# A change to a kernel

A Trainium2 kernel in raw Bass. Each change is traced through the code before it is run; then its result is given, and at the end why.

## The inputs

From the reference program:

~~~python
D_MODEL = 2048
BATCH = 1
SEQ = 256
DEPTH = 1
DEC_BATCH = 8
DEC_SEQ = 4
PAST_LEN = 2048
PAGE_SIZE = 128
HEAD_DIM = 128
N_HEADS_A = 8
N_HEADS_B = 8
N_KV_B = 2
HPG = N_HEADS_B // N_KV_B
D_A = N_HEADS_A * HEAD_DIM
D_B = N_HEADS_B * HEAD_DIM
D_KV_B = N_KV_B * HEAD_DIM
ROPE_DIM = HEAD_DIM // 4
ROPE_THETA = 500000.0
SB_QBLOCK = 128
CMP_LEN = 32
CMP_STRIDE = 16
SLC_BLOCK = 64
N_SELECT = 16
WINDOW = 512
NSA_QBLOCK = 32
WIN_QBLOCK = 128
FORCE_SCORE = 1.0e4
PEER_HEADS = 8
PEER_NKEYS = 128
PEER_N = PEER_NKEYS * PEER_NKEYS
PEER_QDIM = 256
PEER_TOPK = 16
PEER_TBLOCK = 128
ALPHA = (2 * DEPTH) ** 0.25
BETA = (8 * DEPTH) ** -0.25
LN_EPS = 1e-5
IN_SIZES = (D_A, D_A, D_A, D_B, D_KV_B, D_KV_B, D_KV_B, D_KV_B, D_KV_B, D_KV_B, 3 * N_HEADS_B)
VALUE_PARTS = (2, 5, 7, 9)
IN_COLS = 3 * D_A + D_B + 6 * D_KV_B + 3 * N_HEADS_B
kernel_name = "sb_nsa_peer_hybrid_step"
~~~

The reference program's inputs, by name, type and shape:

~~~text
x_prompt: float32 [1, 256, 2048]
x_sample: float32 [8, 4, 2048]
cache_a: float32 [1, 160, 128, 2, 8, 128]
cache_nsa: float32 [1, 160, 128, 4, 2, 128]
state_win: float32 [1, 8, 512, 2, 2, 128]
page_table: int32 [8, 16]
w_in: float32 [1, 2048, 5656]
cmp_pe_k: float32 [1, 32, 128]
cmp_w1_k: float32 [1, 32, 128, 128]
cmp_w2_k: float32 [1, 128, 128]
cmp_pe_v: float32 [1, 32, 128]
cmp_w1_v: float32 [1, 32, 128, 128]
cmp_w2_v: float32 [1, 128, 128]
w_out: float32 [1, 2048, 2048]
ln1_g: float32 [1, 2048]
ln1_b: float32 [1, 2048]
peer_w_query: float32 [1, 2048, 2048]
peer_sub_keys: float32 [1, 2, 128, 128]
peer_u: float32 [1, 16384, 2048]
peer_v: float32 [1, 16384, 2048]
ln2_g: float32 [1, 2048]
ln2_b: float32 [1, 2048]
~~~

## The kernel

This version passes the check below. Parts that the changes do not touch are left out, as marked.

~~~python
from contextlib import ExitStack, contextmanager
import numpy as np
import concourse.bass as bass
from concourse import mybir
F32 = mybir.dt.float32
U32 = mybir.dt.uint32
I32 = mybir.dt.int32
ALU = mybir.AluOpType
ACT = mybir.ActivationFunctionType
AX = mybir.AxisListType
P = 128
DM = 2048
KT = DM // P
NPROMPT = 256
NB, NT = 8, 4
NSMP = NB * NT
# ... lines 17 to 19 left out
NH = 8
NG, HPG = 2, 4
ROPE = 32
SEL_BLOCK, NSEL, NTOP = 64, 33, 16
WIN = 512
NCP = (NPROMPT - 32) // 16 + 1
NCS = (PAST + NT - 32) // 16 + 1
# ... lines 27 to 29 left out
ROWS_1 = NSMP * (GROUPS_1 - 4)
TOK_1 = P + ROWS_1
# ... lines 32 to 40 left out
ALPHA = 2.0 ** 0.25
# ... lines 42 to 46 left out
QA, KA, VA, QB, KC, VC, KS, VS, KW, VW = 0, 8, 16, 24, 32, 34, 36, 38, 40, 42
# ... lines 48 to 53 left out
CONST_COLS = {"ident": 128, "ones": 128, "new_add": 64, "win_add": 4, "cmp_slc": 33, "group": 128, "lower": NSEL * NSEL,
# ... lines 55 to 57 left out
CONST_AT = {}
# ... lines 59 to 63 left out
def constants():
# ... lines 65 to 99 left out
    lo, hi = np.maximum(i * 16, j * SEL_BLOCK), np.minimum(i * 16 + 32, (j + 1) * SEL_BLOCK)
    put("cmp_slc", (np.maximum(hi - lo, 0) / 16).astype(np.float32))
# ... lines 102 to 104 left out
    put("fold", (p[:, None] % NSMP == np.arange(NSMP)[None, :]).astype(np.float32))
# ... lines 106 to 121 left out
UNIT_OUT = {11 + 3 * u: u for u in range(8)}
UNIT_TURN = {14: 0, 16: 1, 18: 2, 21: 3, 24: 4, 27: 5, 30: 6, 33: 7}
SWAP_AT = {STEP[m] + 2: n for n, m in enumerate(ROPED)}
# ... lines 125 to 131 stand in the diff
TAPS = {taps_tick(kv, i) + piece: (kv, i, piece) for kv in range(2) for i in range(2 * NB) for piece in range(2)}
def item_ticks(after):
    return {taps_tick(kv, i) + 1 + after: (kv, i) for kv in range(2) for i in range(2 * NB)}
# ... lines 135 to 155 left out
QUERY_AT = 146
REPLICATE = {32 * (g - 1) + 20 + 2 * q: (g, q) for g in range(2, NGRP) if g != GROUPS_1 + 1 for q in range(4)}
REPLICATE.update({32 * GROUPS_1 + q: (GROUPS_1 + 1, q) for q in range(4)})
# ... lines 159 to 181 left out
class Items:
    def __init__(self, slots):
        self.slot, self.full, self.used, self.room = {}, {}, {}, {}
# ... lines 185 to 191 left out
        self.used[key] = self.n
# ... lines 193 to 224 left out
class Chain:
# ... lines 226 to 232 left out
    def do(self, ins):
        ins.then_inc(self.sem, 1)
        self.n += 1
        self.eng.wait_ge(self.sem, self.value())
    def tell(self, ins, sem, value):
        ins.then_inc(sem, 1)
        self.eng.wait_ge(sem, value)
# ... lines 240 to 248 left out
AT_CONST = 0
AT_SMALL = 2880
AT_H = AT_SMALL + 1344
AT_PROJ = AT_H + 3 * DM
# ... lines 253 to 258 left out
def hybrid_step(nc, dram, outs):
    stream, later_items = Stream(), Background()
    with ExitStack() as ctx:
# ... lines 262 to 264 left out
        bank = [ctx.enter_context(nc.psum_tensor(f"bank{i}", [P, 512], F32)) for i in range(8)]
        def words(at, *shape):
            n = int(np.prod(shape))
            v = sb[:, at:at + n]
            if len(shape) == 1:
                return v
            names = " ".join("abcd"[:len(shape)])
            return v.rearrange(f"p ({names}) -> p {names}", **{"abcd"[i]: s for i, s in enumerate(shape)})
        const = {k: words(AT_CONST + a, CONST_COLS[k]) for k, a in CONST_AT.items()}
# ... lines 274 to 294 left out
        sub_keys = small(2, P)
# ... lines 296 to 318 left out
        item_used = sem("item_used")
# ... lines 320 to 344 left out
        v_a = words(AT_H, 2, NH, P)
        v_b = words(AT_H + 2048, 2, 4, P)
        s_pr = [words(at, 2, 2, 2 * P) for at in (AT_H + 3072, AT_T + 6400)]
        p_pr_t = [words(at, 2, 2, 2, P) for at in (AT_H + 4096, AT_T + 7424)]
        p_prc_t = [words(AT_H + 5120 + 256 * k, 2, P) for k in range(2)]
        s_prc = [words(AT_H + 5632 + 32 * k, 2, 16) for k in range(2)]
        pr_max = [words(AT_H + 5696 + 6 * k, 6) for k in range(2)]
        pr_sum = [words(AT_H + 5708 + 6 * k, 6) for k in range(2)]
# ... lines 353 to 375 left out
        h_nat = words(AT_H, 3, DM)
        h_t = x_t
        norm = words(AT_PROJ + 2304, 2, DM)
        norm_2 = words(AT_PROJ + 2048, 2, DM)
        h_t2 = words(AT_PROJ + 2048, KT, ROWS_2)
        mix_2 = words(AT_CONST + CONST_AT["suffix"], KT, ROWS_P)
# ... lines 382 to 388 stand in the diff
            _tail[0] += int(np.prod(shape))
            return words(at, *shape)
        top_s = tail(16, 16)
# ... lines 392 to 401 left out
        u16, e16 = tail(16), tail(16)
        diag = [tail(NSMP) for _ in range(4)]
        one_hot = tail(32, 16)
# ... lines 405 to 410 stand in the diff
        assert _tail[0] <= AT_X
        kcmp_t = words(AT_PROJ, NB, NG * P)
        vcmp = words(AT_H + 4096, NB, NG * P)
# ... lines 414 to 419 left out
        above = words(AT_PROJ, NSEL, NSEL)
        ties = words(AT_PROJ + 1089, NSEL, NSEL)
        s_slc = words(AT_PROJ, 2080)
        s_win = words(AT_PROJ + 2080, 544)
        p_win_t = words(AT_PROJ + 2624, 5, P)
        p_new_t = words(AT_PROJ + 3264, P)
        o_nsa = words(AT_PROJ + 3392, NG * P)
        s_cmp = words(AT_PROJ + 3648, 2, P)
        imp = words(AT_PROJ + 3904, 2, NSEL)
        rank = words(AT_PROJ + 3970, 2, NSEL)
        p_slc_t = words(AT_PROJ + 4096, NPAGE, P)
# ... lines 431 to 434 left out
        wo_evac, ln_mu, ln_sq, ln_var, ln_sd, h_in, h_turned, h_t_in = (sem(n) for n in (
            "wo_evac", "ln_mu", "ln_sq", "ln_var", "ln_sd", "h_in", "h_turned", "h_t_in"))
        q_in, s_mm, s_in, gate_arg, gate_e, chosen = (sem(n) for n in ("q_in", "s_mm", "s_in", "gate_arg", "gate_e", "chosen"))
        u_full = [sem(f"u_full{k}") for k in range(4)]
        v_full = [sem(f"v_full{k}") for k in range(4)]
        u_used, v_used, act_arg, act_e, w_ready, diag_in, group_out, y_out = (sem(n) for n in (
            "u_used", "v_used", "act_arg", "act_e", "w_ready", "diag_in", "group_out", "y_out"))
# ... lines 442 to 445 left out
        v_fresh_in, v_again, saved = sem("v_fresh_in"), sem("v_again"), sem("saved")
        wo_first, wq_first = sem("wo_first"), sem("wq_first")
        smp_norm_in, smp_tok_in, norm2_in = sem("smp_norm_in"), sem("smp_tok_in"), sem("norm2_in")
# ... lines 449 to 464 stand in the diff
        GATES = {15: (0, 0), 30: (0, 1), 46: (0, 2), 57: (0, 3)}
# ... lines 466 to 471 stand in the diff
            if g == GROUPS_1 + 2:
                return words(AT_T + 6144, KT, P)
            return x_half[(g - 1) % 2] if g >= 2 else (h_rep0, h_rep1)[g]
        block = ctx.enter_context(nc.Block())
        @block.sync
        def _(sp):
            def room(key):
                if stream.room[key]:
                    sp.wait_ge(item_used, stream.room[key])
                return ring[stream.slot[key]], ring_full[stream.slot[key]]
# ... lines 482 to 502 left out
            for k in range(16):
                load(("wo", k), dram["w_out"][k // 4, k % 4].rearrange("p k c -> p (k c)"))
            sp.wait_ge(item_used, stream.used["av", 15, 3])
            sp.wait_ge(o_a_t, 4)
            sp.dma_start(w1_one, dram["cmp_w1"][:, 0].rearrange("p (a l) e -> p a l e", a=2)).then_inc(w1_one_in, 16)
            for k in range(16):
                load(("wq", k), dram["w_query"][k].rearrange("p k n -> p (k n)"))
# ... lines 510 to 538 left out
            for i in range(16):
                later_block(("wo", i), dram["w_out"][i // 4, i % 4].rearrange("p k c -> p (k c)"))
                if i == 3:
                    sp.wait_ge(mix_nsa, 4)
                    sp.dma_start(h_nat[0:ROWS_2, 2, :], dram["tokens"][TOK_1:T]).then_inc(smp_tok_in, 16)
                    for n in range(2):
                        sp.dma_start(smp_norm[0:ROWS_2, n, :], dram["norms"][n:n + 1, :].to_broadcast([ROWS_2, DM])).then_inc(smp_norm_in, 16)
# ... lines 546 to 548 left out
            for n in range(2):
                sp.dma_start(norm_2[:, n, :], dram["norms"][2 + n:3 + n, :].to_broadcast([P, DM])).then_inc(norm2_in, 16)
# ... lines 551 to 554 left out
            for tile, (lo, hi) in enumerate(((0, P), (P, TOK_1), (TOK_1, NPROMPT))):
                sp.wait_ge(y_ready, tile + 1)
                sp.dma_start(outs["out_y"][lo:hi, :], h_nat[0:hi - lo, tile, :]).then_inc(y_out, 16)
# ... lines 558 to 563 left out
        def _(act):
# ... lines 565 to 567 left out
            def evacuate(step):
                act.wait_ge(item_used, stream.used["w_in", ORDER[step]])
                act.activation(proj[:, ORDER[step], :], bank[step % 2][:, 0:T], ACT.Copy).then_inc(proj_evac, 1)
            def unit_out(u):
                act.wait_ge(item_used, stream.used["ak", 2 * u + 1, 3])
                if u >= 2:
                    act.wait_ge(z_turned, u - 1)
                act.activation(z_nat[u % 2], bank[4 + u % 2][:, :], ACT.Copy, scale=SCALE).then_inc(z_nat_in, 1)
# ... lines 576 to 579 left out
            def front(i):
# ... lines 581 to 583 left out
                elif i == 15:
                    act.wait_ge(pc_ab, 1)
                    act.activation(e_pc[:, 0:P], bank[6][:, 0:P], ACT.Copy).then_inc(pc_rows, 1)
# ... lines 587 to 589 left out
                elif i == 21:
                    act.wait_ge(pc_mm, 1)
                    act.activation(prompt_kcmp, bank[6][:, 0:32].rearrange("p (g n) -> p g n", g=NG), ACT.Copy).then_inc(pc_in, 1)
                    act.activation(prompt_vcmp[0:NCP], bank[7][0:NCP, 0:256].rearrange("p (g n) -> p g n", g=NG), ACT.Copy).then_inc(pc_in, 1)
                if i in UNIT_OUT:
                    unit_out(UNIT_OUT[i])
                if i == 23:
                    act.wait_ge(new_pe, 1)
                    act.activation(z_new[0:NSMP], bank[7][0:NSMP, 0:256].rearrange("p (h n) -> p h n", h=NH), ACT.Copy, scale=SCALE).then_inc(new_act, 1)
# ... lines 599 to 617 left out
            def values_out():
                for n in range(6):
                    act.wait_ge(vp_turned, n + 1)
                    dst = (v_a[:, n // 2, 4 * (n % 2):4 * (n % 2) + 4] if n < 4 else v_b[:, n - 4])
                    act.activation(dst, bank[4 + n % 4][:, :].rearrange("p (a b) -> p a b", a=4), ACT.Copy).then_inc(vp_in, 1)
# ... lines 623 to 631 left out
            def sparse_turned_in(u):
# ... lines 633 to 638 left out
                act.activation(p_prc_t[u % 2][0:NCP], cmp_bank[0:NCP, 0:256].rearrange("p (a b) -> p a b", a=2), ACT.Copy).then_inc(pb_turned_in, 1)
            def stick_in(k):
                for j in range(2):
# ... lines 642 to 644 left out
                    act.activation(z_pr[k % 3][:, j], STICK_BANKS[k][j][:, 0:3 * P], ACT.Copy, scale=SCALE).then_inc(pa_z_in, 1)
# ... lines 646 to 652 left out
            act.wait_ge(item_used, stream.used["av", 7, 3])
            for c in range(2):
                act.activation(o_a[:, 0, c], bank[6 + c][:, :], ACT.Copy).then_inc(o_a_in, 1)
# ... lines 656 to 674 left out
            act.wait_ge(item_used, stream.used["av", 15, 3])
            for c in range(2):
                act.activation(o_a[:, 1, c], bank[c][:, :], ACT.Copy).then_inc(o_a_in, 1)
            def norm_square(n, tt, c, junk):
                act.wait_ge(ln_mu, c)
                act.activation(junk[0:n], h_nat[0:n, tt, :], ACT.Square, bias=ln[0:n, 8 + tt:9 + tt],
                               accum_out=ln[0:n, 12 + tt:13 + tt]).then_inc(ln_sq, 1)
            def norm_root(n, tt, c):
                act.wait_ge(ln_var, c)
                act.activation(ln[0:n, 16 + tt:17 + tt], ln[0:n, 12 + tt:13 + tt], ACT.Sqrt).then_inc(ln_sd, 1)
            def turned_rows(tt):
                n = (P, ROWS_1)[tt]
                for c in range(4):
                    act.wait_ge(h_turned, 4 * tt + c + 1)
                    act.activation(h_t[:, 4 * c:4 * c + 4, P * tt:P * tt + n],
                                   bank[6 + c % 2][:, 0:4 * n].rearrange("p (a b) -> p a b", a=4), ACT.Copy).then_inc(h_t_in, 1)
            act.activation(ln[:, 41:42], ones[:, 0:1], ACT.Sqrt)
# ... lines 692 to 699 stand in the diff
                act.activation(b, b, ACT.Exp).then_inc(gate_e, 1)
            def gelu_exp16(r):
                act.wait_ge(act_arg, r + 1)
                act.activation(e16, u16, ACT.Exp, scale=-GELU_C).then_inc(act_e, 1)
            def replicate(g, q):
                if g == GROUPS_1 + 2:
                    act.wait_ge(later_used, later_items.n)
                elif g >= 4:
                    act.wait_ge(rep_used, g - 1)
                tile, own = place(g)
                src = h_nat[own, tile, :].rearrange("p (a b) -> p a b", a=KT)
# ... lines 711 to 742 stand in the diff
                if n >= 2:
                    act.wait_ge(cmp_turned, n - 1)
                act.activation(cmp_rows[:, n % 2], bank[(7, 3)[n % 2]][:, 0:256], ACT.Copy).then_inc(cmp_rows_in, 1)
# ... lines 746 to 760 left out
                    act.dma_start(rows[:, 256 * j:256 * j + 256], src.rearrange("a p n -> (a p) n")).then_inc(full, 16)
            def cmp_exp_of(kv, b):
                act.wait_ge(gelu_arg, NB * kv + b + 2)
# ... lines 764 to 769 stand in the diff
                for h in range(2):
                    act.activation(s_cmp[:, h, 0:NCS], bank[5 + h][:, 0:NCS], ACT.Exp, bias=soft[:, 2 + h:3 + h], scale=SCALE,
                                   accum_out=soft[:, 4 + h:5 + h]).then_inc(cmp_exp, 1)
            def pick_sums():
                act.wait_ge(cmp_sum, 1)
                act.activation(sum_cmp_t[0:NCS], bank[5][0:NCS, 0:256].rearrange("p (h n) -> p h n", h=2), ACT.Copy).then_inc(cmp_sum_in, 1)
# ... lines 776 to 780 left out
            def turned_out(h, n):
                act.wait_ge(turned, 6 * h + n + 1)
                src = bank[(5, 6, 7, 2)[n % 4]]
                if n < 4:
                    ins = act.activation(p_slc_t[:, 4 * n:4 * n + 4, :], src[:, :].rearrange("p (a b) -> p a b", a=4), ACT.Copy)
                elif n == 4:
                    ins = act.activation(p_win_t[:, 0:4, :], src[:, :].rearrange("p (a b) -> p a b", a=4), ACT.Copy)
                else:
                    act.wait_ge(padded, 1)
                    ch.do(act.activation(p_new_t[0:NSMP], src[0:NSMP, 0:P], ACT.Copy))
                    ch.do(act.activation(p_win_t[0:NSMP, 4, :], src[0:NSMP, P:2 * P], ACT.Copy))
                    ins = act.activation(p_cmp_t[0:NCS, h, :], src[0:NCS, 2 * P:3 * P], ACT.Copy)
                ins.then_inc(turned_in, 1)
            def turned_second(c):
                act.wait_ge(h_turned, 8 + c + 1)
                act.activation(h_t2[:, 4 * c:4 * c + 4, :], bank[6 + c % 2][:, 0:4 * ROWS_2].rearrange("p (a b) -> p a b", a=4), ACT.Copy
                               ).then_inc(h_t_in, 1)
            def background(t):
# ... lines 799 to 821 left out
                if d == 9:
                    norm_square(ROWS_2, 2, 3, words(AT_PROJ + 4096, DM))
                elif d == 10:
                    norm_root(ROWS_2, 2, 3)
# ... lines 826 to 828 left out
                d = t - QUERY_AT
                for m in range(2 * d - 2, 2 * d) if 1 <= d < 9 else ():
                    act.wait_ge(later_used, later_items.used["wq", m])
                    if m >= 2:
                        act.wait_ge(s_mm, 18 + m - 1)
                    act.activation(q_t[:, m % 2, 0:ROWS_2], bank[2 + m % 2][:, 0:ROWS_2], ACT.Copy).then_inc(q_in, 1)
                for m in range(2 * d - 4, 2 * d - 2) if 2 <= d < 10 else ():
                    act.wait_ge(s_mm, 18 + m + 1)
                    act.activation(s_key[2][0:ROWS_2, m, :], bank[4 + m % 2][0:ROWS_2, 0:P], ACT.Copy).then_inc(s_in, 1)
                if 240 <= t < 244:
                    c = t - 240
                    act.wait_ge(later_used, later_items.n)
                    act.activation(end_rows[32 * c:32 * c + 32], h_nat[ROWS_P:ROWS_2, 2, 512 * c:512 * c + 512], ACT.Copy).then_inc(parts_in, 1)
                if t == 260:
                    norm_square(P, 0, 4, words(AT_T, DM))
                elif t == 263:
                    norm_root(P, 0, 4)
                elif t == 269:
                    norm_square(ROWS_1, 1, 5, words(AT_T + DM, DM))
                elif t == 272:
                    norm_root(ROWS_1, 1, 5)
                elif t == 280:
                    norm_square(ROWS_P, 2, 6, words(AT_T, DM))
                elif t == 283:
                    norm_root(ROWS_P, 2, 6)
            def diagonal_of(s):
# ... lines 855 to 859 left out
                act.activation(diag[j % 4], const["fold"], ACT.Copy, scale=w16[:, r % 2, j:j + 1]).then_inc(diag_in, 1)
            for t in range(SLOTS_ALL + LAG):
                if t in GATE_EXPS:
# ... lines 863 to 871 stand in the diff
                    odd_rows(*item)
            act.activation(ln[:, 40:41], ones[:, 0:1], ACT.Sqrt)
            act.wait_ge(ln_mu, 7)
# ... lines 875 to 881 left out
        def _(pe):
            def arrived(*key):
                pe.wait_ge(ring_full[stream.slot[key]], stream.full[key])
                return ring[stream.slot[key]]
            def project(step):
                w = arrived("w_in", ORDER[step])
                pe.wait_ge(proj_evac, step + 1)
                for kt in range(KT):
                    mm = pe.matmul(bank[step % 2][:, 0:T], w[:, kt * P:(kt + 1) * P], x_t[:, kt, :],
                                   start=(kt == 0), stop=(kt == KT - 1))
                mm.then_inc(item_used, 1)
            def swap(n):
# ... lines 894 to 896 left out
                pe.matmul(bank[2][:, 0:T], const["swap"], proj[:, ROPED[n], :], start=True, stop=True).then_inc(swapped, 1)
            def gate_logits():
                pe.wait_ge(wg_in, 16)
                for kt in range(KT):
                    mm = pe.matmul(bank[7][0:24, 0:T], w_gate[:, kt, :], x_t[:, kt, :], start=(kt == 0), stop=(kt == KT - 1))
# ... lines 902 to 909 left out
            def gate_spread():
                pe.wait_ge(gate_tok, 1)
                for h in range(2):
                    mm = pe.matmul(bank[6][:, 24 * h:24 * h + 24], const["tok_row"][0:NSMP, P * h:P * h + P],
                                   smp_gate_tok[0:NSMP], start=True, stop=True, skip_group_check=True)
                mm.then_inc(gate_rows, 1)
            def bias_sum():
                pe.wait_ge(bias_part, 1)
                for kv in range(2):
                    mm = pe.matmul(bank[7][:, kv:kv + 1], pe_part[:, kv, :], ones[:, 0:1], start=True, stop=True, skip_group_check=True)
                mm.then_inc(bias_ready, 1)
            def prompt_taps():
                pe.wait_ge(pc_rows, 2)
                for l in range(16):
                    for kv in range(2):
                        for part in range(2):
# ... lines 926 to 936 left out
            def key_scores(i):
# ... lines 938 to 943 left out
                for h in range(NH):
                    for b4 in range(4):
                        mm = pe.matmul(bank[4 + u % 2][32 * b4:32 * b4 + 32, 256 * pp:256 * pp + 256], q_pad_a[:, half, b4, h],
                                       rows[b4][:, :, h, :], start=(h == 0), stop=(h == NH - 1), skip_group_check=True)
                        if h == NH - 1:
                            mm.then_inc(item_used, 1)
# ... lines 950 to 970 left out
            def sample_values(i, j):
# ... lines 972 to 979 left out
                for c in range(2):
                    for b4 in range(4):
# ... lines 982 to 985 left out
                        if j == 1 and c == 1:
                            mm.then_inc(item_used, 1)
# ... lines 988 to 1026 left out
            def prompt_values():
                pe.wait_ge(sa_arg, 8)
                pe.wait_ge(o_a_in, 2)
                for n in range(6):
                    if n >= 4:
                        pe.wait_ge(vp_in, n - 3)
                    for j in range(4):
                        kt, m = (n // 2, VA + 4 * (n % 2) + j) if n < 4 else (n - 4, (VS, VS + 1, VW, VW + 1)[j])
# ... lines 1035 to 1052 left out
            for h in range(NH):
                mm = pe.matmul(bank[3][:, NSMP * h:NSMP * h + NSMP], v_fresh[0:NSMP, h, :], z_new[0:NSMP, h, :], start=True, stop=True,
                               skip_group_check=True)
# ... lines 1056 to 1094 left out
            def stick_scores(k):
# ... lines 1096 to 1101 left out
                for j in range(2):
# ... lines 1103 to 1105 left out
                    pe.matmul(bk[:, 2 * P:3 * P], proj[:, KA + h, P:2 * P], proj[:, QA + h, P:2 * P], start=True, stop=True,
                              skip_group_check=True).then_inc(pa_z, 1)
            def stick_sums(k):
                pe.wait_ge(pa_sp, k + 1)
                for j in range(2):
# ... lines 1111 to 1114 left out
                    pe.matmul(bk[:, 2 * P:3 * P], const["suffix"], sp[:, j, 2 * P:3 * P], start=False, stop=True,
                              skip_group_check=True).then_inc(pa_g, 1)
            def stick_values(k):
                pe.wait_ge(pa_w, k + 1)
                for j in range(2):
                    bk, z = STICK_BANKS[k][j], z_pr[k % 3]
                    pe.matmul(bk[:, 0:2 * P], v_a[:, 0, 2 * k + j, :], z[:, j, 0:2 * P], start=True, stop=False, skip_group_check=True)
                    pe.matmul(bk[:, P:2 * P], v_a[:, 1, 2 * k + j, :], z[:, j, 2 * P:3 * P], start=False, stop=True,
                              skip_group_check=True).then_inc(pa_pv, 1)
# ... lines 1124 to 1165 left out
            def out_rows(k, tt):
                n, kq = k // 4, k % 4
                w = arrived("wo", k).rearrange("p (k c) -> p k c", k=4)
                parts, rows = (1, P) if tt == 0 else (PARTS_1, ROWS_1)
                for kt in range(4):
                    own = slice(rows * (kt % parts), rows * (kt % parts) + rows)
                    mm = pe.matmul(bank[3 * (n % 2) + tt][own, :], mix(4 * kq + kt)[:, P * tt:P * tt + rows], w[:, kt, :],
                                   start=(kq == 0 and kt < parts), stop=(kq == 3 and kt >= 4 - parts))
                return mm
            def turn_prompt(tt):
                n = (P, ROWS_1)[tt]
                pe.wait_ge(h_in, tt + 1)
                for c in range(4):
                    if 4 * tt + c >= 2:
                        pe.wait_ge(h_t_in, 4 * tt + c - 1)
                    for j in range(4):
# ... lines 1182 to 1235 stand in the diff
            def later_arrived(key):
                pe.wait_ge(later_full[later_items.slot[key]], later_items.full[key])
                return later_rows[later_items.slot[key]]
            def taps(kv, i, piece):
# ... lines 1240 to 1247 left out
                for l in range(8 * piece, 8 * piece + 8):
                    mm = pe.matmul(bank[(7, 3)[n % 2]][:, 0:256], rows[:, :, l], w1_one[:, :, l, :],
                                   start=(l == 0), stop=(l == 15), skip_group_check=True)
                if piece == 1:
                    mm.then_inc(later_used, 1)
            def taps_turn(kv, i):
# ... lines 1254 to 1257 left out
                for part in range(2):
                    dst = bank[2][:, 1 - part:257 - part].rearrange("p (g c) -> p g c", g=NG)[:, :, 64 * half:64 * half + 64]
                    mm = pe.matmul(dst.rearrange("p g (q j) -> p q g j", j=8), cmp_rows[:, n % 2, P * part:P * part + P],
                                   ident.rearrange("p (q g j) -> p q g j", g=NG, j=8), start=(half == 0 and part == 0), stop=(half == 1 and part == 1),
                                   skip_group_check=True)
                mm.then_inc(cmp_turned, 1)
            def second(kv, b):
# ... lines 1265 to 1270 left out
                else:
                    for g in range(NG):
                        mm = pe.matmul(bank[4][:, P * g:P * g + P], h_cmp[b % 2][:, P * g:P * g + P], cmp_w2[:, 1, :],
                                       start=True, stop=True, skip_group_check=True)
# ... lines 1275 to 1284 left out
            def pick_group():
                pe.wait_ge(cmp_p, 2)
                for h in range(2):
                    mm = pe.matmul(bank[5][0:NCS, P * h:P * h + P], s_cmp[:, h, 0:NCS], const["group"], start=True, stop=True,
                                   skip_group_check=True)
# ... lines 1290 to 1394 left out
            def turn_second(c):
# ... lines 1396 to 1399 left out
                for j in range(4):
                    kt = 4 * c + j
# ... lines 1402 to 1404 left out
            def query_of(m):
# ... lines 1406 to 1408 left out
                if m >= 2:
                    pe.wait_ge(q_in, 18 + m - 1)
# ... lines 1411 to 1413 left out
            def score_of(m):
                pe.wait_ge(q_in, 18 + m + 1)
                if m >= 2:
                    pe.wait_ge(s_in, 32 + m - 1)
                pe.matmul(bank[4 + m % 2][0:ROWS_2, 0:P], q_t[:, m % 2, 0:ROWS_2], sub_keys[:, m % 2, :], start=True, stop=True).then_inc(s_mm, 1)
            def background(t):
# ... lines 1420 to 1489 left out
            for n in range(2):
# ... lines 1491 to 1494 left out
                for c in range(4):
                    mm = pe.matmul(bank[6][32 * c:32 * c + 32, n:n + 1], const["fold"], ln[:, (33, 35)[n]:(34, 36)[n]], start=True, stop=True,
                                   skip_group_check=True)
                mm.then_inc(folded_out, 1)
        @block.vector
        def _(dve):
# ... lines 1501 to 1515 left out
            def gate_of_rows():
                dve.wait_ge(gate_rows, 1)
                for h in range(2):
                    own = gate_tmp[:, h].rearrange("p (h b) -> p h b", b=3)
# ... lines 1520 to 1522 left out
            def pad_queries():
                dve.wait_ge(proj_evac, 2 + NH)
                ch.do(dve.memset(q_pad_a, 0.0))
                for half in range(2):
                    for h in range(NH):
                        src = proj[:, QA + h, PTOK + 16 * half:PTOK + 16 * half + 16].rearrange("p (b t) -> p b t", t=NT)
                        ins = dve.tensor_copy(q_pad_a[:, half, :, h, NT * h:NT * h + NT], src)
                        ch.tell(ins, q_pad_a_in, 1) if half and h == NH - 1 else ch.do(ins)
            def bias_rows(kv):
# ... lines 1532 to 1536 left out
                ins = dve.tensor_reduce(pe_part[:, kv], pe_quarter.rearrange("p q e -> p e q"), AX.X, ALU.add)
# ... lines 1538 to 1577 left out
            def decay_later(half):
# ... lines 1579 to 1582 left out
                for q in range(NPAGE - 2, -1, -1):
                    ins = dve.tensor_tensor(later[:, q], later[:, q + 1], sp_t[:, q + 1], ALU.add)
# ... lines 1585 to 1736 left out
            for half in range(2):
                for h in range(NH):
# ... lines 1739 to 1741 left out
                    own = bank[4 + 2 * half + h // 4][:, P * (h % 4):P * (h % 4) + P].rearrange("p (b h t) -> p b h t", b=4, h=NH)[:, :, h]
                    dve.tensor_tensor(rows, rows, own, ALU.add).then_inc(mix_a, 1)
# ... lines 1744 to 1753 left out
            for k, m in enumerate((QA, QB)):
                ch.do(dve.tensor_copy(mix_2[:, NH * k:NH * k + NH, :], proj[:, m:m + NH, TOK_1:NPROMPT]))
            dve.wait_ge(v_again, 1)
# ... lines 1757 to 1774 stand in the diff
            def norm_var(n, tt, c):
                dve.wait_ge(ln_sq, c)
                v = ln[0:n, 12 + tt:13 + tt]
                ch.tell(dve.tensor_scalar(v, v, 1.0 / DM, EPS, ALU.mult, ALU.add), ln_var, c)
            def norm_scale(n, tt, gain, c, done, count):
                x, sd, mu = h_nat[0:n, tt, :], ln[0:n, 16 + tt:17 + tt], ln[0:n, 8 + tt:9 + tt]
                dve.wait_ge(ln_sd, c)
                ch.do(dve.reciprocal(sd, sd))
                ch.do(dve.scalar_tensor_tensor(out=x, in0=x, scalar=mu, in1=gain[0:n, 0, :], op0=ALU.add, op1=ALU.mult))
# ... lines 1784 to 1793 stand in the diff
                if tt == 0:
                    dve.wait_ge(norm_in, 32)
                norm_scale(rows, tt, norm, tt + 1, h_in, tt + 1)
# ... lines 1797 to 1801 left out
                ch.do(dve.max(s[:, 8:16], w))
                ch.do(dve.max_index(i[:, 8:16], s[:, 8:16], w))
            def head_part(tt, h, part):
# ... lines 1805 to 1811 stand in the diff
                                            top_s[r, 2 * h, :, None].to_broadcast([r.stop - r.start, 16, 16]),
                                            top_s[r, 2 * h + 1, None, :].to_broadcast([r.stop - r.start, 16, 16]), ALU.add))
                    top16(r, cand[r], best_s[r, 16 * h:16 * h + 16], best_j[r, 16 * h:16 * h + 16])
            def first_ranks(tt, h0, count):
                r = rows_of[tt]
                at = slice(16 * h0, 16 * (h0 + count))
                bs = best_s[r, at].rearrange("p (h k) -> p h k", h=count)
                ch.do(dve.tensor_copy(f_a[r, 0:count], bs[:, :, 0]))
                ins = dve.tensor_tensor(bs, bs, f_a[r, 0:count, None].to_broadcast([r.stop - r.start, count, 16]), ALU.subtract)
                if (h0 + count) % 2:
                    ch.do(ins)
                else:
                    ch.tell(ins, gate_arg, 4 * tt + (h0 + count) // 2)
# ... lines 1825 to 1828 left out
                ms = slice(2 * h0, 2 * (h0 + count))
                ch.do(dve.tensor_copy(top_f[r, ms], top_i[r, ms]))
                keys_of(tt, h0, count, f_a, i_a, 0)
            def keys_of(tt, h0, count, f, i, c):
                r = rows_of[tt]
                at = slice(16 * h0, 16 * (h0 + count))
                oh = one_hot[r, 0:16 * count]
                ch.do(dve.tensor_tensor(oh, f[r, at, None].to_broadcast([r.stop - r.start, 16 * count, 16]),
                                        const["iota16"][r, None, :].to_broadcast([r.stop - r.start, 16 * count, 16]), ALU.is_equal))
                for h in range(count):
# ... lines 1839 to 1841 left out
            def second_ranks(tt, h0, count):
                r = rows_of[tt]
                at = slice(16 * h0, 16 * (h0 + count))
                keys_of(tt, h0, count, f_b, i_b, 1)
                ch.do(dve.scalar_tensor_tensor(out=expert_nat[r, at], in0=i_a[r, at], scalar=float(P), in1=i_b[r, at],
                                               op0=ALU.mult, op1=ALU.add))
            def fold(dst, nat, g, cols):
                tile, rows = place(g)
                at = rows.start + rows_of[tile].start
                own = nat[at:at + 32, 4 * cols.start:4 * cols.stop].rearrange("p (s q) -> p q s", q=4)
                for q in range(4):
                    dve.tensor_copy(dst[32 * q:32 * q + 32, g, cols], own[:, q, :]).then_inc(dve_step, 1)
                    ch.n += 1
                dve.wait_ge(dve_step, ch.n)
            def gates_of(tt, p):
                r = rows_of[tt]
                at = slice(32 * p, 32 * p + 32)
# ... lines 1859 to 1930 left out
            def pick_above(h):
                other = imp[:, h, None, :].to_broadcast([P, NSEL, NSEL])
                own = imp[:, h, :, None].to_broadcast([P, NSEL, NSEL])
# ... lines 1934 to 1945 left out
            def slc_out(h, ph):
                dve.wait_ge(later_used, later_items.used["ks", h, 4 * ph + 3])
# ... lines 1948 to 1960 left out
            def win_out(h):
                dve.wait_ge(later_used, later_items.used["kw", h, 1])
# ... lines 1963 to 1975 left out
            def values_out(h):
                dve.wait_ge(later_used, later_items.used["vw", h, 1])
# ... lines 1978 to 1984 left out
            def second_rows(n):
                if n == 0:
                    dve.wait_ge(smp_tok_in, 16)
                dve.wait_ge(later_used, later_items.used["wo", 4 * n + 3])
# ... lines 1989 to 1991 left out
            def background(s):
# ... lines 1993 to 2058 left out
            def gather_dot(s):
# ... lines 2060 to 2064 left out
                dve.tensor_tensor_reduce(out=u, in0=u, in1=replica(g), scale=1.0, scalar=0.0, op0=ALU.mult, op1=ALU.add,
                                         accum_out=act16[:, r % 2, j:j + 1]).then_inc(u_used, 1)
            def act_start(r):
                dve.wait_ge(u_used, 16 * (r + 1))
# ... lines 2069 to 2075 left out
            def act_finish(r):
                a = act16[:, r % 2]
                first = shared_from(16 * r)
                if first is not None:
                    k = r - 2 * first
                    gates = peer_gate[:, first:first + 2, 8 * k:8 * k + 8].rearrange("p g (h k) -> p h g k", k=4)
                    own = a.rearrange("p (h g k) -> p h g k", h=2, g=2)
                else:
                    gates, own = peer_gate[:, r // 2, 16 * (r % 2):16 * (r % 2) + 16], a
# ... lines 2085 to 2091 left out
            def collect(g):
                dve.wait_ge(v_used, LAST_OF[g] + 1)
                tt, own = place(g)
                for c in range(4):
                    hh = h_nat[own, tt, 512 * c:512 * c + 512]
                    ins = dve.scalar_tensor_tensor(out=hh, in0=hh, scalar=ALPHA, in1=bank[g % 2][32 * c:32 * c + 32, :], op0=ALU.mult, op1=ALU.add,
# ... lines 2098 to 2129 left out
        def _(pool):
            pool.wait_ge(item_used, 1)
# ... lines 2132 to 2141 left out
            pool.dma_start(sub_keys, dram["sub_keys"]).then_inc(sub_in, 16)
# ... lines 2143 to 2146 left out
            pool.wait_ge(item_used, stream.used["av", 12, 3])
# ... lines 2148 to 2152 left out
            pool.dma_start(h_nat[0:ROWS_1, 1, :], dram["tokens"][P:TOK_1]).then_inc(tok_in, 16)
            pool.wait_ge(rows_out, 64)
            for i in range(2):
                pool.dma_start(norm[:, i, :], dram["norms"][i:i + 1, :].to_broadcast([P, DM])).then_inc(norm_in, 16)
            pool.wait_ge(chosen, 1)
            pool.wait_ge(item_used, stream.used["wo", 15])
# ... lines 2159 to 2166 left out
            def v_of(s):
                if s == 0:
                    pool.wait_ge(item_used, stream.n)
# ... lines 2170 to 2244 left out
~~~

## The check

Each version is built for the chip and then run in the instruction-level simulator with its race detector on. The run must end, and the outputs must be finite and agree with the reference within bounds. A version can fail by a data race, a semaphore race, a deadlock, NaN or inf, wrong values, a read of memory that it has not written, or a refusal by the build. The simulator fills memory that was never written with NaN and refuses most reads of bytes that still belong to an earlier tile.

## Change 1, to the kernel above

~~~diff
--- before.py
+++ after.py
@@ -125,7 +125,7 @@
 SUMS_AT = {28: 0, 29: 1, 30: 2, 31: 3, 39: 4, 40: 5, 41: 6, 42: 7}
 LAG = 19
 SLOTS_ALL = 32 * NGRP
-TAPS_AT = 10
+TAPS_AT = 12
 def taps_tick(kv, i):
     n = 2 * NB * kv + i
     return TAPS_AT + 5 * n // 2
@@ -382,7 +382,7 @@
         smp_norm = words(AT_PROJ, 2, DM)
         s_key = [words(AT_PROJ, 16, P), words(AT_H + DM, 16, P), words(AT_PROJ, 16, P)]
         x_half = [words(AT_X, KT, T)[:, :, P * k:P * k + P] for k in range(2)]
-        h_rep0, h_rep1 = words(AT_PROJ + 4096, KT, P), words(AT_PROJ + 2048, KT, P)
+        h_rep0, h_rep1 = words(AT_H + 4096, KT, P), words(AT_PROJ + 2048, KT, P)
         _tail = [AT_PROJ + 6144]
         def tail(*shape):
             at = _tail[0]
@@ -405,6 +405,7 @@
         q_t = tail(2, NPROMPT)
         cmp_rows = q_t
         x_cmp, e_cmp, u_cmp = tail(256), tail(256), tail(256)
+        q_part, q_one = words(_tail[0] - 768, 3, P), words(_tail[0] - 384, 3, ROWS_1)
         h_cmp = [tail(256), tail(256)]
         v_new = tail(4, P)
         p_cmp_t = tail(2, P)
@@ -449,16 +450,16 @@
         parts_in, folded_out = sem("parts_in"), sem("folded_out")
         y_ready = sem("y_ready")
         rows_of = [slice(0, P), slice(P - ROWS_1, P), slice(0, ROWS_2)]
-        HEAD_PARTS = {1: (0, 1, 0), 3: (0, 1, 1), 4: (0, 1, 2)}
-        HEAD_PARTS.update({6 + 3 * k + part: (0, 2 + k, part) for k in range(2) for part in range(3)})
+        HEAD_PARTS = {part: (0, 1, part) for part in range(3)}
+        HEAD_PARTS.update({4 + 3 * k + part: (0, 2 + k, part) for k in range(2) for part in range(3)})
         HEAD_PARTS.update({16 * p + at: (0, 2 * p + 2 + k, part) for p in (1, 2)
                            for k, slots in enumerate(((1, 3, 4), (6, 7, 9))) for part, at in enumerate(slots)})
         HEAD_PARTS.update({56 + 6 * h + 2 * part: (1, h, part) for h in range(NH) for part in range(3)})
         HEAD_PARTS.update({QUERY_AT + 3 + 4 * h + part: (2, h, part) for h in range(NH) for part in range(3)})
-        EXPERT_PARTS = {12: (0, 1, 0), 13: (0, 1, 1), 27: (0, 2, 0), 28: (0, 2, 1), 43: (0, 3, 0), 44: (0, 3, 1)}
+        EXPERT_PARTS = {10: (0, 1, 0), 11: (0, 1, 1), 27: (0, 2, 0), 28: (0, 2, 1), 43: (0, 3, 0), 44: (0, 3, 1)}
         EXPERT_PARTS.update({67 + 12 * p + 2 * part: (1, p, part) for p in range(4) for part in range(2)})
         EXPERT_PARTS.update({QUERY_AT + 10 + 8 * p + part: (2, p, part) for p in range(1, 4) for part in range(2)})
-        EXPERT_HEADS = {5: (0, 1), QUERY_AT + 6: (2, 0), QUERY_AT + 10: (2, 1)}
+        EXPERT_HEADS = {3: (0, 1), QUERY_AT + 6: (2, 0), QUERY_AT + 10: (2, 1)}
         GATE_EXPS = {6: (0, 0), 13: (0, 1), 30: (0, 2), 46: (0, 3)}
         GATE_EXPS.update({69 + 12 * p: (1, p) for p in range(4)})
         GATE_EXPS.update({QUERY_AT + 12 + 8 * p: (2, p) for p in range(4)})
@@ -466,6 +467,9 @@
         GATES.update({71 + 12 * p: (1, p) for p in range(4)})
         GATES.update({QUERY_AT + 15 + 8 * p: (2, p) for p in range(4)})
         BOTH = slice(0, 32)
+        FIRST_SCORES = {(0, 0): 1, (1, 0): 2, (2, 0): 3, (3, 0): 4, (3, 1): 5, (0, 1): 6, (1, 1): 7, (2, 1): 8}
+        def scores_taken(m, tt):
+            return 32 + m + 1 if tt == 2 else FIRST_SCORES.get((m, tt), 2 * m + tt + 1)
         EXPERT_FOLDS = {47: 2, 49: 3, 108: 4, QUERY_AT + 37: 7, QUERY_AT + 38: 8}
         GATE_FOLDS = {59: 2, 60: 3, 112: 4, QUERY_AT + 41: 7, QUERY_AT + 42: 8}
         def replica(g):
@@ -692,8 +696,6 @@
             norm_square(P, 0, 1, words(AT_PROJ + 9216, DM))
             norm_root(P, 0, 1)
             turned_rows(0)
-            norm_square(ROWS_1, 1, 2, words(AT_PROJ + 6400, DM))
-            norm_root(ROWS_1, 1, 2)
             def exp_of_gates(tt, p):
                 b = best_s[rows_of[tt], 32 * p:32 * p + 32]
                 act.wait_ge(gate_arg, 4 * tt + p + 1)
@@ -711,32 +713,46 @@
                 act.activation(replica(g)[32 * q:32 * q + 32], src, ACT.Copy).then_inc(rep_in, 1)
             def score_in(m, tt, count):
                 act.wait_ge(s_mm, count)
-                own = rows_of[tt]
-                act.activation(s_key[tt][own, m, :], bank[2 + m % 2][own, P * tt:P * tt + P], ACT.Copy).then_inc(s_in, 1)
-            def scores_in(m):
-                for tt in range(2):
-                    score_in(m, tt, m + 3)
-            for m in range(2):
+                own, at = rows_of[tt], P * (2 if (m, tt) == (2, 1) else tt)
+                act.activation(s_key[tt][own, m, :], bank[2 + m % 2][own, at:at + P], ACT.Copy).then_inc(s_in, 1)
+            def first_queries(m):
                 act.wait_ge(wq_first, m + 1)
-                act.activation(q_t[:, m, 0:P], bank[m][:, 0:P], ACT.Copy).then_inc(q_in, 1)
-            for m in range(2):
-                score_in(m, 0, m + 1)
+                act.activation(q_t[:, m % 2, 0:P], bank[(0, 5, 1)[m]][:, 0:P], ACT.Copy).then_inc(q_in, 1)
+            def queries(m):
+                act.wait_ge(item_used, stream.used["wq", m])
+                act.activation(q_t[:, m % 2, 0:TOK_1], bank[m % 2][:, 0:TOK_1], ACT.Copy).then_inc(q_in, 1)
+            replicate(0, 0)
+            norm_square(ROWS_1, 1, 2, words(AT_PROJ + 6400, DM))
+            norm_root(ROWS_1, 1, 2)
+            first_queries(0)
+            first_queries(1)
+            score_in(0, 0, 1)
+            score_in(1, 0, 2)
+            replicate(0, 1)
+            first_queries(2)
             turned_rows(1)
-            for q in range(4):
-                replicate(0, q)
-            for m in range(2):
-                act.wait_ge(item_used, stream.used["wq", m])
-                act.activation(q_t[:, m, P:TOK_1], bank[m][:, P:TOK_1], ACT.Copy).then_inc(q_in, 1)
-            for m in range(2):
-                score_in(m, 1, m + 3)
-            for m in range(2, 17):
+            replicate(0, 2)
+            act.wait_ge(item_used, stream.used["wq", 2])
+            act.activation(q_part, bank[4][:, 0:3 * P].rearrange("p (m q) -> p m q", m=3), ACT.Copy).then_inc(q_in, 1)
+            score_in(2, 0, 3)
+            replicate(0, 3)
+            queries(3)
+            act.wait_ge(wq_first, 4)
+            act.activation(q_one, bank[4][:, 3 * P:3 * P + 3 * ROWS_1].rearrange("p (m t) -> p m t", m=3), ACT.Copy).then_inc(q_in, 1)
+            for tt in range(2):
+                score_in(3, tt, 4)
+            for m in range(4, 17):
                 if m < 16:
-                    act.wait_ge(item_used, stream.used["wq", m])
-                    act.activation(q_t[:, m % 2, 0:TOK_1], bank[5 if m == 2 else m % 2][:, 0:TOK_1], ACT.Copy).then_inc(q_in, 1)
-                if m > 2:
-                    scores_in(m - 1)
-                if m < 6:
-                    replicate(1, m - 2)
+                    queries(m)
+                if m == 4:
+                    score_in(0, 1, 5)
+                    score_in(1, 1, 5)
+                    score_in(2, 1, 6)
+                else:
+                    for tt in range(2):
+                        score_in(m - 1, tt, m + 2)
+                if m < 8:
+                    replicate(1, m - 4)
             def rows_in(kv, i):
                 n = 2 * NB * kv + i
                 act.wait_ge(later_used, later_items.used["cmp", kv, i])
@@ -764,6 +780,8 @@
                 act.activation(e_cmp, u_cmp, ACT.Exp, scale=-GELU_C).then_inc(gelu_exp, 1)
             def cmp_out(kv, b):
                 act.wait_ge(cmp_mm, NB * kv + b + 1)
+                if kv and b == 0:
+                    act.wait_ge(u_used, 64)
                 act.activation((vcmp if kv else kcmp_t)[:, b, :], bank[4][:, 0:256], ACT.Copy).then_inc(cmp_in, 1)
             def pick_exps():
                 act.wait_ge(cmp_neg, 2)
@@ -863,9 +881,9 @@
                     exp_of_gates(*GATE_EXPS[t])
                 if t in REPLICATE:
                     replicate(*REPLICATE[t])
-                background(t)
                 if 17 <= t <= SLOTS_ALL + 1 and t % 16 == 1:
                     gelu_exp16(t // 16 - 1)
+                background(t)
                 if LAG - 1 <= t < SLOTS_ALL + LAG - 1:
                     diagonal_of(t - LAG + 1)
                 for item in ODD_PAGES.get(t, ()):
@@ -1182,54 +1200,77 @@
                         kt = 4 * c + j
                         mm = pe.transpose(bank[6 + c % 2][:, n * j:n * j + n], h_nat[0:n, tt, P * kt:P * kt + P], ident[0:n, 0:n])
                     mm.then_inc(h_turned, 1)
-            for k in range(12):
-                if k % 4 == 0 and k >= 8:
-                    pe.wait_ge(wo_evac, 2)
+            for k in range(8):
                 out_rows(k, 0)
                 out_rows(k, 1).then_inc(item_used, 1)
-            pe.wait_ge(wo_evac, 4)
-            for k in range(12, 16):
-                mm = out_rows(k, 0)
-            mm.then_inc(wo_first, 1)
-            for k in range(12, 16):
+            for n in range(2, 4):
+                pe.wait_ge(wo_evac, 2 * n - 2)
+                for k in range(4 * n, 4 * n + 4):
+                    mm = out_rows(k, 0)
+                mm.then_inc(wo_first, 1)
+            for k in range(8, 16):
                 out_rows(k, 1).then_inc(item_used, 1)
             turn_prompt(0)
             pe.wait_ge(sub_in, 16)
             pe.wait_ge(h_t_in, 4)
             def score_rows(m, tt):
-                q = q_t[:, m % 2, 0:P] if tt == 0 else q_t[:, m % 2, P:TOK_1]
-                return pe.matmul(bank[2 + m % 2][rows_of[tt], P * tt:P * tt + P], q, sub_keys[:, m % 2, :],
+                q = q_t[:, m % 2, 0:P] if tt == 0 else q_one[:, m] if m < 3 else q_t[:, m % 2, P:TOK_1]
+                at = P * (2 if (m, tt) == (2, 1) else tt)
+                return pe.matmul(bank[2 + m % 2][rows_of[tt], at:at + P], q, sub_keys[:, m % 2, :],
                                  start=True, stop=True, skip_group_check=True)
             def score(m):
-                pe.wait_ge(q_in, m + 3)
-                pe.wait_ge(s_in, max(3, 2 * (m - 1)))
+                pe.wait_ge(q_in, m + 3 if m > 3 else 5)
+                if m > 3:
+                    pe.wait_ge(s_in, 2 * (m - 1))
                 score_rows(m, 0)
                 score_rows(m, 1).then_inc(s_mm, 1)
-            def query_rows(m, lo, hi):
+            def query_rows(m, count):
                 w = arrived("wq", m)
                 for kt in range(KT):
-                    mm = pe.matmul(bank[5 if m == 2 else m % 2][:, lo:hi], w[:, P * kt:P * kt + P], h_t[:, kt, lo:hi],
+                    mm = pe.matmul(bank[5 if m == 1 else 1 if m == 2 else m % 2][:, 0:count], w[:, P * kt:P * kt + P], h_t[:, kt, 0:count],
                                    start=(kt == 0), stop=(kt == KT - 1), skip_group_check=True)
                 return mm
-            query_rows(0, 0, P).then_inc(wq_first, 1)
-            query_rows(1, 0, P).then_inc(wq_first, 1)
-            pe.wait_ge(q_in, 1)
-            score_rows(0, 0).then_inc(s_mm, 1)
-            query_rows(2, 0, P)
-            pe.wait_ge(q_in, 2)
-            score_rows(1, 0).then_inc(s_mm, 1)
+            def query_parts(m):
+                w = arrived("wq", m)
+                for kt in range(KT):
+                    own = slice(ROWS_1 * (kt % 4), ROWS_1 * (kt % 4) + ROWS_1)
+                    mm = pe.matmul(bank[4][own, P * m:P * m + P], h_t[:, kt, P:TOK_1], w[:, P * kt:P * kt + P],
+                                   start=(kt < 4), stop=(kt >= KT - 4), skip_group_check=True)
+                mm.then_inc(item_used, 1)
+            def query_sum(m):
+                return pe.matmul(bank[4][:, 3 * P + ROWS_1 * m:3 * P + ROWS_1 * m + ROWS_1], q_part[:, m], const["fold"],
+                                 start=True, stop=True, skip_group_check=True)
+            query_rows(0, P).then_inc(wq_first, 1)
+            query_rows(1, P).then_inc(wq_first, 1)
+            for m in range(2):
+                pe.wait_ge(q_in, m + 1)
+                score_rows(m, 0).then_inc(s_mm, 1)
+            pe.wait_ge(wo_evac, 7)
+            query_rows(2, P).then_inc(wq_first, 1)
             turn_prompt(1)
             pe.wait_ge(h_t_in, 8)
-            query_rows(0, P, TOK_1).then_inc(item_used, 1)
-            query_rows(1, P, TOK_1).then_inc(item_used, 1)
+            pe.wait_ge(wo_evac, 8)
+            for m in range(3):
+                query_parts(m)
             pe.wait_ge(q_in, 3)
-            score_rows(0, 1).then_inc(s_mm, 1)
-            query_rows(2, P, TOK_1).then_inc(item_used, 1)
+            pe.wait_ge(s_in, 1)
+            score_rows(2, 0).then_inc(s_mm, 1)
+            query_rows(3, TOK_1).then_inc(item_used, 1)
             pe.wait_ge(q_in, 4)
+            for m in range(3):
+                mm = query_sum(m)
+            mm.then_inc(wq_first, 1)
+            pe.wait_ge(s_in, 2)
+            score(3)
+            query_rows(4, TOK_1).then_inc(item_used, 1)
+            pe.wait_ge(q_in, 6)
+            pe.wait_ge(s_in, 4)
+            score_rows(0, 1)
             score_rows(1, 1).then_inc(s_mm, 1)
-            for m in range(3, 16):
-                pe.wait_ge(q_in, max(4, m + 1))
-                query_rows(m, 0, TOK_1).then_inc(item_used, 1)
+            score_rows(2, 1).then_inc(s_mm, 1)
+            for m in range(5, 16):
+                pe.wait_ge(q_in, m + 1)
+                query_rows(m, TOK_1).then_inc(item_used, 1)
                 score(m - 1)
             score(15)
             pe.wait_ge(s_in, 32)
@@ -1757,18 +1798,20 @@
             ch.do(dve.memset(v_new, 0.0))
             ch.tell(dve.tensor_copy(v_new[0:NSMP], bank[2][0:NSMP, :].rearrange("p (a b) -> p a b", a=4)), saved, 1)
             dve.wait_ge(tok_in, 32)
-            def prompt_rows(n, tt):
+            def prompt_rows(n, tt, count):
                 parts, rows = (1, P) if tt == 0 else (PARTS_1, ROWS_1)
                 hh = h_nat[0:rows, tt, 512 * n:512 * n + 512]
                 for k in range(parts):
                     part = bank[3 * (n % 2) + tt][rows * k:rows * k + rows, :]
                     ins = dve.scalar_tensor_tensor(out=hh, in0=hh, scalar=ALPHA if k == 0 else 1.0, in1=part, op0=ALU.mult, op1=ALU.add,
                                                    accum_out=ln[0:rows, 20 + 4 * tt + n:21 + 4 * tt + n])
-                    ch.do(ins) if k < parts - 1 else ch.tell(ins, wo_evac, 2 * n + tt + 1)
-            for n in range(3):
+                    ch.do(ins) if k < parts - 1 else ch.tell(ins, wo_evac, count)
+            for n in range(2):
                 dve.wait_ge(item_used, stream.used["wo", 4 * n + 3])
                 for tt in range(2):
-                    prompt_rows(n, tt)
+                    prompt_rows(n, tt, 2 * n + tt + 1)
+            dve.wait_ge(wo_first, 1)
+            prompt_rows(2, 0, 5)
             def norm_mean(n, tt, c):
                 ch.do(dve.tensor_reduce(ln[0:n, 4 + tt:5 + tt], ln[0:n, 20 + 4 * tt:24 + 4 * tt], AX.X, ALU.add))
                 ch.tell(dve.tensor_scalar(ln[0:n, 8 + tt:9 + tt], ln[0:n, 4 + tt:5 + tt], -1.0 / DM, None, ALU.mult), ln_mu, c)
@@ -1784,10 +1827,12 @@
                 ch.tell(dve.scalar_tensor_tensor(out=x, in0=x, scalar=sd, in1=gain[0:n, 1, :], op0=ALU.mult, op1=ALU.add), done, count)
             for tt in range(2):
                 if tt:
+                    dve.wait_ge(item_used, stream.used["wo", 11])
+                    prompt_rows(2, 1, 7)
                     dve.wait_ge(item_used, stream.used["wo", 15])
                 else:
-                    dve.wait_ge(wo_first, 1)
-                prompt_rows(3, tt)
+                    dve.wait_ge(wo_first, 2)
+                prompt_rows(3, tt, 6 + 2 * tt)
                 rows = (P, ROWS_1)[tt]
                 norm_mean(rows, tt, tt + 1)
                 norm_var(rows, tt, tt + 1)
@@ -1805,7 +1850,7 @@
                 r = rows_of[tt]
                 if part < 2:
                     m = 2 * h + part
-                    dve.wait_ge(s_in, 32 + m + 1 if tt == 2 else 2 * m + tt + 1 if m >= 2 else 2 * tt + m + 1)
+                    dve.wait_ge(s_in, scores_taken(m, tt))
                     top16(r, s_key[tt][r, m, :], top_s[r, m, :], top_i[r, m, :])
                 else:
                     ch.do(dve.tensor_tensor(cand[r].rearrange("p (a b) -> p a b", a=16),
~~~

### Trace

1. The diff, hunk by hunk.
- `TAPS_AT` 10 to 12: moves the `TAPS` and item ticks.
- `h_rep0` moves from `AT_PROJ + 4096` to `AT_H + 4096`.
- `q_part`, `q_one`: new names inside the 768 words of `x_cmp`, `e_cmp`, `u_cmp`.
- `HEAD_PARTS`, `EXPERT_PARTS`, `EXPERT_HEADS`: earlier slots for tile 0. `FIRST_SCORES` and `scores_taken`: `s_in` values.
- ACT start: `score_in`, `first_queries`, `queries`, new order, banks 0, 1, 4, 5, 2, 3; semaphores `q_in`, `s_in`, `wq_first`, `s_mm`.
- `cmp_out`: a wait `u_used >= 64`. `gelu_exp16` goes before `background(t)`.
- PE: w_out order, `wo_first` now reaches 2, `query_parts`, `query_sum`, score order.
- DVE: `prompt_rows` takes a count; `wo_evac` order changes; head waits use `scores_taken`.

2. The w_out phase. The banks are `bank[3 * (n % 2) + tt]`: n=2 uses 0 and 1, n=3 uses 3 and 4. DVE counts for `wo_evac` are (0,0)1, (0,1)2, (1,0)3, (1,1)4, (2,0)5, (3,0)6, (2,1)7, (3,1)8. PE waits `2 * n - 2`, so 2 before n=2 and 4 before n=3. These cover banks 0 and 1, then 3 and 4. DVE waits `wo_first` 1, then 2, and then the item counts of wo 11 and wo 15. No cycle appears.

3. Query banks. `query_rows(0)` writes bank 0 after `h_t_in >= 4`, which follows `prompt_rows(3, 0, 6)`, hence past evacuation 5. `query_rows(2, P)` writes bank 1 after `pe.wait_ge(wo_evac, 7)`. `query_parts` writes bank 4 after `pe.wait_ge(wo_evac, 8)`. `query_rows(3)` reuses bank 1 after `q_in >= 3`; `query_rows(4)` reuses bank 0, read at `q_in` 1. For m=5 the wait is 6, and bank 1 was read at 5; for m=6 it is 7, and bank 0 was read at 7. These close.

4. Values from `query_parts`. Taking `ROWS_1` as 32, which `const["fold"]` with 32 columns requires, `own` takes the four quadrants by `kt % 4`. `start=(kt < 4)` opens each quadrant and kt 12 to 15 close them. By the Trainium skill's PSUM page a first matmul clears bits, not data, over bank and quadrant, so m=1 only clears the bits of finished m=0. `query_sum` gives out[q, t] as the sum over p with p % 32 == t, in columns 384 to 479 of 512. It runs after `pe.wait_ge(q_in, 4)`, which is the read into `q_part`. The algebra is right.

5. `q_in` on ACT: first queries 1, 2, 3; `q_part` 4; `queries(3)` 5; `q_one` 6; `queries(4)` 7. PE's `score(3)` waits 5, the tile-1 scores wait 6 and `score(4)` waits 7. `s_mm` on PE: (0,0)1, (1,0)2, (2,0)3, `score(3)` 4, (1,1)5, (2,1)6, `score(4)` 7. ACT waits 1, 2, 3, 4, 4, 5, 5, 6, then `m + 2` = 7 at m=5. These agree. Overwrites of `q_t` are covered too: `queries(4)` follows `score_in(2, 0, 3)`, and `queries(5)` follows `score_in(3, tt, 4)`.

6. `s_in` on ACT: (0,0)1, (1,0)2, (2,0)3, (3,0)4, (3,1)5, (0,1)6, (1,1)7, (2,1)8, (4,0)9. `FIRST_SCORES` matches, and (4,0) gives 2·4+0+1 = 9. DVE's head waits are right.

7. PE's waits on `s_in` before each score write. (2,0) goes to bank 2, columns 0:128, after `s_in >= 1`, the read of (0,0): closed. `score(3)` goes to bank 3, columns 0:128 and 128:256 on partitions 96:128, after `s_in >= 2`, the read of (1,0): closed.

8. The next block is
`pe.wait_ge(q_in, 6)`, `pe.wait_ge(s_in, 4)`, `score_rows(0, 1)`, `score_rows(1, 1).then_inc(s_mm, 1)`.
For (1,1), `at = P * (2 if (m, tt) == (2, 1) else tt)` is 128 and the bank is `2 + 1 % 2` = 3. The output is therefore `bank[3][96:128, 128:256]`. For (3,1) it is the same bank, rows and columns. Is ACT's read of (3,1) finished? That read is `s_in` 5, and the wait is for 4, which is only (3,0).

9. Could another edge cover it? `q_in >= 6` is met by the `q_one` copy, which stands before `score_in(3, tt, 4)` on ACT. `query_rows(4)` waits only for its ring slot, filled by a DMA. `score_rows(0, 1)` has no wait of its own. `queries(4)`, which follows the read of (3,1) on ACT, raises `q_in` to 7, and PE waits for 7 only later, in `score(4)`. ACT's own queue order makes (3,1) start after (3,0), but says nothing about PE. No edge orders the ACT read of `bank[3][96:128, 128:256]` before the PE write of (1,1) there.

10. The next score. `score(4)` waits `2 * (m - 1)` = 6, the read of (0,1), and writes bank 2, columns 0:128 on all partitions. (2,1) lies in bank 2, columns 256:384, partitions 96:128, and its read is `s_in` 8. Bytes differ, but bank and quadrant are shared. The skill's PSUM page says that a TensorE write and a ScalarE read on one bank and quadrant collide even at disjoint columns. `q_in >= 7` again precedes that read on ACT. This is a second unordered pair. From `score(5)` on, the wait 8 covers (3,*) and (1,1) in bank 3, and `score(6)` with 10 covers (4,1) in bank 2.

11. `q_part` and `q_one` take 384 + 96 of the 768 words. The `norm_square` junk at `AT_PROJ + 6400` is written by ACT earlier, and DVE's heads follow `ln_sq` 2. The `x_cmp` users come with the taps, after the scores (`pe.wait_ge(s_in, 32)`). Closed.

12. `h_rep0` covers the same words as `vcmp`. The first kv=1 `cmp_out` waits for `u_used` 64, and the `act_finish` indexing pairs two shared groups over 64 slots, so the dots on replica 0 are done. The tick of that `cmp_out` is left out, so a cycle with DVE cannot be excluded or shown. `kcmp_t` at `AT_PROJ` still follows the heads it overlays: b=5 comes after tick 39, while head 5 ends at slot 25.

13. Head slots: head 1 ends at slot 2 and its expert work is at 3; head 3 ends at slot 9 and its expert part is at 10, before the exponent at 13. Closed.

14. Weighing. The write of (1,1) against the read of (3,1) is on identical PSUM bytes with no ordering path, one count short, and stands in straight-line code executed once on every run. The bank 2 pair comes just after it. Counts and values otherwise agree, so nothing printed stops the run sooner. The forecast is a data race reported in bank 3 between PE and ACT.

Verdict before the run: it fails with a data race (chance of passing: 5 in 100).

### Result

The version failed with a data race.

~~~text
PsumBankConflict: PSUM bank conflict (core 0): PE WRITE(bank3) and the earlier Activation READ(bank3) both use PSUM bank 3, partitions 96-127, and nothing orders them: the earlier instruction is Activation instruction #196 and engine PE is only synchronized with Activation instructions through #195.
Prior Instruction I-8405 : ACT Activation wait:S[s_mm]>=4 out=[dt.float32@sb_set+5113856:[[53200, 32], [1, 128]]] in=[dt.float32@bank3_set+49280:[[512, 32], [1, 128]], 0, 1, 0] func=ActivationFunctionType.Copy  update:S[s_in]++1
Current Instruction I-15961 :  PE Matmult out=[dt.float32@bank3_set+49280:[[512, 32], [1, 128]]] in=[dt.float32@sb_set+4001:[[53200, 128], [1, 128]], dt.float32@sb_set+21328:[[53200, 128], [1, 32]]] start_tensor_calc=True stop_tensor_calc=True tile_size=(128, 32) tile_position=(0, 96)  update:S[s_mm]++1
~~~

## Trying a fix

Steps 8 to 10 found this: Activation #196 (I-8405, wait `s_mm` 4) is the read of (3,1), and I-15961 is the write of (1,1). PE needs `s_in` 5, and `score(4)` 8. Likewise (2,1) is written unordered beside the read of (0,1), so ACT must await `s_mm` 6.

~~~diff
--- before.py
+++ after.py
@@ -746,6 +746,6 @@
                     queries(m)
                 if m == 4:
-                    score_in(0, 1, 5)
-                    score_in(1, 1, 5)
+                    score_in(0, 1, 6)
+                    score_in(1, 1, 6)
                     score_in(2, 1, 6)
                 else:
@@ -1222,5 +1222,5 @@
                 pe.wait_ge(q_in, m + 3 if m > 3 else 5)
                 if m > 3:
-                    pe.wait_ge(s_in, 2 * (m - 1))
+                    pe.wait_ge(s_in, max(8, 2 * (m - 1)))
                 score_rows(m, 0)
                 score_rows(m, 1).then_inc(s_mm, 1)
@@ -1265,5 +1265,5 @@
             query_rows(4, TOK_1).then_inc(item_used, 1)
             pe.wait_ge(q_in, 6)
-            pe.wait_ge(s_in, 4)
+            pe.wait_ge(s_in, 5)
             score_rows(0, 1)
             score_rows(1, 1).then_inc(s_mm, 1)
~~~

`s_in` 5 orders the reads of (3,0) and (3,1) before (1,1); `s_mm` 6 puts all three tile-1 reads after their writes; `s_in` 8 finishes them before `score(4)`. No counter total changes. ACT reaches its eighth read without `score(4)`, so these waits form no cycle. The remaining risk is a hidden fault in the moved `h_rep0`, the `cmp_out` wait or the shifted slots, whose neighbours are partly left out. Chance of passing: 80 in 100.

The patched version deadlocked.

~~~text
DeadlockException: Deadlock detected!
simulate(): machine quiescent with 42 timeline(s) still parked — deadlock:
  core 0 I-11290: parked on SemWait { wait: SyncWait { sync_type: semaphore, id: 240, ant_name: Some("later_used"), wait_mode: sem_ge_imm, wait_value: Some(41), wait_reg: None }, receive_overhead_ns: 4 }
  core 0 I-17478: parked on DeviceAcquire { device: Engine { engine: PE, component: WAIT_STAGE }, role: OTHER, parts: DeviceParts { mask: 65535, mode: 0 } }
  core 0 I-17478: parked on SemWait { wait: SyncWait { sync_type: semaphore, id: 134, ant_name: Some("cmp_in"), wait_mode: sem_ge_imm, wait_value: Some(16), wait_reg: None }, receive_overhead_ns: 29 }
  core 0 I-17479: parked on DeviceAcquire { device: Engine { engine: PE, component: WAIT_STAGE }, role: OTHER, parts: DeviceParts { mask: 65535, mode: 0 } }
[cut]
~~~

### A second try, on top of the first

The bank 3 fault is gone; the run shows a deadlock that it hid. In the two PE lines for I-17478, PE waits for `cmp_in` 16: both kinds of `cmp_out` for all eight batches. The last, (1,7), belongs to n = 31. `TAPS_AT` 12 gives its second piece tick 12 + 77 + 1 = 90 instead of 88, while the uses of `vcmp` likely stand at fixed ticks. So PE likely waits before `second(1, 7)`, or ACT waits in `gelu_exp16`, now ahead of `background(t)`, before giving (1,7). The old tick and order end both. `cmp_out` then comes two ticks earlier, and 64 asks too much: by the `act_finish` view a round's slot is 8h + 4g + k, so replica 0 ends at slot 48 + 11 = 59, count 60.

~~~diff
--- before.py
+++ after.py
@@ -126,5 +126,5 @@
 LAG = 19
 SLOTS_ALL = 32 * NGRP
-TAPS_AT = 12
+TAPS_AT = 10
 def taps_tick(kv, i):
     n = 2 * NB * kv + i
@@ -782,5 +782,5 @@
                 act.wait_ge(cmp_mm, NB * kv + b + 1)
                 if kv and b == 0:
-                    act.wait_ge(u_used, 64)
+                    act.wait_ge(u_used, 60)
                 act.activation((vcmp if kv else kcmp_t)[:, b, :], bank[4][:, 0:256], ACT.Copy).then_inc(cmp_in, 1)
             def pick_exps():
@@ -882,7 +882,7 @@
                 if t in REPLICATE:
                     replicate(*REPLICATE[t])
+                background(t)
                 if 17 <= t <= SLOTS_ALL + 1 and t % 16 == 1:
                     gelu_exp16(t // 16 - 1)
-                background(t)
                 if LAG - 1 <= t < SLOTS_ALL + LAG - 1:
                     diagonal_of(t - LAG + 1)
~~~

The tick and order are those of the version that passed, so `cmp_in` 16 should come before its use. The count falls by four for two ticks less, leaving more room than the wait that this run likely passed. The new query order, `h_rep0` place and head slots stay. The risks are the left-out slot order of replica 0, since a use at slot 60 or later would race with `vcmp`, and a cycle in the left-out background ticks. Chance of passing: 68 in 100.

The patched version passed the check.

The pass confirms both repairs together: the bank 3 and bank 2 edges and the end of the deadlock. The patched version was not run on a chip. It cures the faults, but gives up the change's `TAPS_AT` 12 and its `gelu_exp16` order. The second try guessed at left-out lines, and no run shows that "64 asks too much". By its own forecast, the failed run likely passed that wait.

## Why change 1 failed

The rule that decides the race is that a PE write and an ACT read of one bank and quadrant must be ordered; it is in the message and the Trainium skill's PSUM page. Before the change, the tile-1 reads of m 0 and 1 raised `s_in` to 3 and 4, and `score(m)` waited `max(3, 2 * (m - 1))`, which covered the last read in its bank.

The second fault is a deadlock. Engines with in-order queues, scheduled by ticks, must not wait for a step that stands behind a wait on their own later work. The change moved the taps two ticks later and put `gelu_exp16` ahead of `background(t)`. The run shows PE parked for the full count of `cmp_in`. The cycle itself passes through left-out lines, so which of the two moves closed it, or whether the `u_used` wait that the change added had a part, is not shown. The later taps are the likeliest cause.

On a chip, simultaneous access raises an error and can spoil the read, and an early write would give ACT the wrong scores; how often timing would expose it was not run.

The trace in hindsight. The forecast was right. Steps 8 and 9 decided it, with the exact bank, rows, columns and the count one short; step 6 supplied the order 1 to 9 that they rest on. Steps 10 and 14 missed one pair, so step 14's "Counts and values otherwise agree" is false: `score_rows(2, 1)` writes bank 2, partitions 96-127, right after `score_rows(1, 1)` raises `s_mm` to 5, with no wait, while ACT's read of (0,1) in that bank and quadrant starts on that same 5. It comes before the pair of step 10 and after the bank 3 pair, so the forecast stands. No run reached either bank 2 pair unrepaired; the patched version orders both, with `s_mm` 6 on ACT and `s_in` 8 before `score(4)`.

The trace also missed the deadlock, which the race hid. Step 1 noted that `TAPS_AT` moves the item ticks, and no step compared the new ticks with the waits on `cmp_in`. Step 12 left a cycle open because the tick of `cmp_out` is left out. The deadlock shows PE at the full count, so it likely lies past the first kv=1 `cmp_out` that step 12 weighed.

To carry over. When matmuls are reordered across reused PSUM banks, list the increments of both engines in their new issue order and check that each write is ordered against every read in that bank and quadrant, disjoint columns included: either the write waits, directly or through other engines' waits, for a count that includes the read, or the read waits in the same way for a count that includes the write. When a schedule constant moves, check also, for each wait that stays at a fixed tick, that the waiting engine's own steps which the producer needs still come before that wait.
